# A change to a kernel

A Trainium2 kernel in raw Bass. Each change is traced through the code before it is run; then its result is given, and at the end why.

## The inputs

From the reference program:

~~~python
D_MODEL = 1024
BATCH = 1
SEQ = 256
DEPTH = 2
DEC_BATCH = 1
DEC_SEQ = 64
PAST_LEN = 256
CHUNK = 64
D_MIX = D_MODEL
CONV_DIM = D_MIX // 2
CONV_W = 3
GLA_HEADS = 4
GLA_DV = D_MIX - CONV_DIM
GLA_HEAD_V = GLA_DV // GLA_HEADS
GLA_HEAD_K = GLA_HEAD_V // 2
GLA_QK = GLA_HEADS * GLA_HEAD_K
GATE_RANK = 16
GATE_TEMP = 16.0
D_FF = 3584
N_EXPERTS = 8
TOP_K = 2
N_DENSE = (DEPTH + 1) // 2
N_MOE = DEPTH // 2
ALPHA = (2 * DEPTH) ** 0.25
BETA = (8 * DEPTH) ** -0.25
LN_EPS = 1e-5
IN_COLS = 3 * CONV_DIM + 2 * GLA_QK + 2 * GLA_DV + GATE_RANK
IN_SPLITS = (CONV_DIM, 2 * CONV_DIM, 3 * CONV_DIM, 3 * CONV_DIM + GLA_QK, 3 * CONV_DIM + 2 * GLA_QK,
             3 * CONV_DIM + 2 * GLA_QK + GLA_DV, 3 * CONV_DIM + 2 * GLA_QK + 2 * GLA_DV)
kernel_name = "hymba_conv_gla_deepnorm_stream_step"
_drawn_inputs = setup_inputs
def setup_inputs(seed: int = 0) -> dict:
    key = jax.random.key(seed)
    ks = jax.random.split(key, 24)
    f32 = jnp.float32
    def nrm(k, shape, scale):
        return jax.random.normal(k, shape, f32) * scale
    return {
        "x_prompt": nrm(ks[0], (BATCH, SEQ, D_MODEL), 1.0),
        "x_sample": nrm(ks[1], (DEC_BATCH, DEC_SEQ, D_MODEL), 1.0),
        "cache_conv": nrm(ks[2], (DEPTH, DEC_BATCH, CONV_W - 1, CONV_DIM), 1.0),
        "state_gla": nrm(ks[3], (DEPTH, DEC_BATCH, GLA_HEADS, GLA_HEAD_K, GLA_HEAD_V), 0.5),
        "ln_mix_g": 1.0 + nrm(ks[4], (DEPTH, D_MODEL), 0.02),
        "ln_mix_b": nrm(ks[5], (DEPTH, D_MODEL), 0.02),
        "w_in": nrm(ks[6], (DEPTH, D_MODEL, IN_COLS), D_MODEL ** -0.5),
        "w_alpha2": nrm(ks[7], (DEPTH, GATE_RANK, GLA_QK), GATE_RANK ** -0.5),
        "b_alpha": nrm(ks[8], (DEPTH, GLA_QK), 0.1),
        "conv_w": nrm(ks[9], (DEPTH, CONV_W, CONV_DIM), CONV_W ** -0.5),
        "gla_norm_g": 1.0 + nrm(ks[10], (DEPTH, GLA_HEAD_V), 0.02),
        "w_out": nrm(ks[11], (DEPTH, D_MIX, D_MODEL), BETA * D_MIX ** -0.5),
        "ln_ffn_g": 1.0 + nrm(ks[12], (DEPTH, D_MODEL), 0.02),
        "ln_ffn_b": nrm(ks[13], (DEPTH, D_MODEL), 0.02),
        "ffn_w_gate": nrm(ks[14], (N_DENSE, D_MODEL, D_FF), D_MODEL ** -0.5),
        "ffn_w_up": nrm(ks[15], (N_DENSE, D_MODEL, D_FF), D_MODEL ** -0.5),
        "ffn_w_down": nrm(ks[16], (N_DENSE, D_FF, D_MODEL), BETA * D_FF ** -0.5),
        "moe_router": nrm(ks[17], (N_MOE, D_MODEL, N_EXPERTS), D_MODEL ** -0.5),
        "moe_w_gate": nrm(ks[18], (N_MOE, N_EXPERTS, D_MODEL, D_FF), D_MODEL ** -0.5),
        "moe_w_up": nrm(ks[19], (N_MOE, N_EXPERTS, D_MODEL, D_FF), D_MODEL ** -0.5),
        "moe_w_down": nrm(ks[20], (N_MOE, N_EXPERTS, D_FF, D_MODEL), BETA * D_FF ** -0.5),
    }
def setup_inputs(seed=0):
    import zlib
    import numpy as np
    out = dict(_drawn_inputs(seed))
    spreads = {}
    factors = {'gla_norm_g': 6.596}
    for name, (base, spread) in spreads.items():
        noise = np.random.default_rng([zlib.crc32(name.encode()), seed]).standard_normal(out[name].shape)
        drawn = base * np.exp(spread * noise) if base else spread * noise
        out[name] = jnp.asarray(drawn.astype(out[name].dtype))
    for name, factor in factors.items():
        out[name] = (out[name] * factor).astype(out[name].dtype)
    return out
~~~

## The kernel

This version passes the check below. Parts that the changes do not touch are left out, as marked.

~~~python
from contextlib import ExitStack
import concourse.bass as bass
from concourse import mybir
F32 = mybir.dt.float32
F32R = mybir.dt.float32r
I32 = mybir.dt.int32
ALU = mybir.AluOpType
ACT = mybir.ActivationFunctionType
AXX = mybir.AxisListType.X
P = 128
UNIT = 2048
RAW = 6
SPLIT = 3
# ... lines 14 to 16 left out
def hybrid_stream_step(nc, x_prompt, x_sample, cache_conv, state_gla, ln_mix_g, ln_mix_b, w_in, w_alpha2,
# ... lines 18 to 20 left out
    DEPTH, D, IN_COLS = w_in.shape
    SEQ, DEC = x_prompt.shape[1], x_sample.shape[1]
    T = SEQ + DEC
    _, _, HEADS, DK, DV = state_gla.shape
    CONV_W, CONV = conv_w.shape[1:]
    RANK = w_alpha2.shape[1]
    F = ffn_w_gate.shape[2]
    E = moe_router.shape[2]
    ALPHA = (2 * DEPTH) ** 0.25
    GATE_TEMP = 16.0
    CHUNK = 64
    KT = D // P
    TT = -(-T // P)
# ... lines 34 to 38 left out
    CT = CONV // P
# ... lines 40 to 60 left out
    assert PER_CHUNK % RAW == 0 and PER_CHUNK % SPLIT == 0
    assert U_IN[1] == U_FFN + PER_CHUNK * FC
    MORE = 4
    BASE = E // 2 - 1
    STATIC = 2 * BASE
    SLOTS = STATIC + MORE + 2
# ... lines 67 to 79 stand in the diff
            if last and c == PC - 1:
                steps += [("down", c - 1, 0), ("T", c, 0), ("down", c - 1, 1)]
            elif c == PC - 1:
# ... lines 83 to 97 stand in the diff
            return ctx.enter_context(nc.sbuf_tensor(name, shape, dt))
        def sem(name):
            return ctx.enter_context(nc.semaphore(name))
        raw = sb("raw", [P, RAW * UNIT])
        whi = sb("whi", [P, SPLIT * UNIT], F32R)
        wlo = sb("wlo", [P, SPLIT * UNIT], F32R)
# ... lines 104 to 107 left out
        before = sb("before", [P, P])
# ... lines 109 to 121 left out
        u_mem = sb("u_mem", [P, CT * (T + 2 * (CONV_W - 1))])
# ... lines 123 to 153 left out
        v_tok = sbm("v_tok", [P, TT, HEADS * DV])
        kd_tok = sbm("kd_tok", [P, TT * HEADS * DK])
# ... lines 156 to 193 left out
        y_2 = sbx(rows_b, "y_2", [P, TT, D])
# ... lines 195 to 209 left out
        sbl("xg_rest", [P, KT * 4 * P - 2 * D])
        sg = sbl("sg", [P, 2, 512])
# ... lines 212 to 217 stand in the diff
        ident_r = sbl("ident_r", [P, P], F32R)
        ys = sbl("ys", [P, D])
# ... lines 220 to 255 left out
        sq_sums = sbl("sq_sums", [P, 2, TT])
        neg_mean = sbl("neg_mean", [P, TT])
        eps_1 = sbl("eps_1", [P, TT])
# ... lines 259 to 264 left out
        ps = [ctx.enter_context(nc.psum_tensor(f"ps{b}", [P, 512], F32)) for b in range(8)]
        raw_landed = [sem(f"raw_landed{r}") for r in range(RAW)]
        hi_ready, lo_ready, unit_used = sem("hi_ready"), sem("lo_ready"), sem("unit_used")
        prm_landed, small_landed, state_landed, half_landed = (sem(n) for n in (
            "prm_landed", "small_landed", "state_landed", "half_landed"))
        x_landed = [[sem(f"x_landed{h}_{t}") for t in range(TT)] for h in range(2)]
        const_step, const_ready = sem("const_step"), sem("const_ready")
        lr_split = sem("lr_split")
        prm_turned, prm_ready, x_turned = sem("prm_turned"), sem("prm_ready"), sem("x_turned")
        x_ready, xh_ready, xl_ready = sem("x_ready"), sem("xh_ready"), sem("xl_ready")
        tile_done = sem("tile_done")
        summed, sq_summed, squared, mean_done, msq_done, mean_sq, var_step, ln_var, rstd_ready, centered, scaled = (
            sem(n) for n in ("summed", "sq_summed", "squared", "mean_done", "msq_done", "mean_sq", "var_step", "ln_var",
                             "rstd_ready", "centered", "scaled"))
        by_layer = lambda name: [sem(f"{name}{l}") for l in range(DEPTH)]
# ... lines 280 to 287 stand in the diff
            by_layer(n) for n in ("cv_step", "y_conv", "yh_ready", "yl_ready", "r_ready"))
        col_hi, col_lo, nmr_ready, x_unit, x_norm = (sem(n) for n in ("col_hi", "col_lo", "nmr_ready", "x_unit", "x_norm"))
        tile_scaled, tile_shifted = sem("tile_scaled"), sem("tile_shifted")
        d_silu, d_hid, d_hh, d_hl, d_added = (sem(n) for n in ("d_silu", "d_hid", "d_hh", "d_hl", "d_added"))
        mean_copied, turned_in = sem("mean_copied"), sem("turned_in")
        lg_turned, cleared = sem("lg_turned"), sem("cleared")
        lg_done, xt_done, xth_ready, xtl_ready, rt_step, rt_exp, pos_done, ctl_ready = (sem(n) for n in (
            "lg_done", "xt_done", "xth_ready", "xtl_ready", "rt_step", "rt_exp", "pos_done",
            "ctl_ready"))
# ... lines 297 to 302 stand in the diff
            "y_parked", "last_parked", "rows_known", "acc_ready", "combined", "acc_hi_ready",
            "acc_lo_ready"))
        x_cleared, x_filled, slots_known, x_sent, x_back = (sem(n) for n in (
            "x_cleared", "x_filled", "slots_known", "x_sent", "x_back"))
        y_fetched = [[sem(f"y_fetched{m}_{t}") for t in range(TT)] for m in range(2)]
        gT_hi_ready = sem("gT_hi_ready")
        r_tok, sum_ready, mean_tok, mean_ready, sq_tok, ln_tok, rs_ready, z_ready = (sem(n) for n in (
            "r_tok", "sum_ready", "mean_tok", "mean_ready", "sq_tok", "ln_tok", "rs_ready", "z_ready"))
        y_ready, y_stored, stored = sem("y_ready"), sem("y_stored"), sem("stored")
# ... lines 312 to 315 left out
        def part(t, n, ring, h):
            return flat(t, n, ring)[:, UNIT // 2 * h:UNIT // 2 * h + UNIT // 2]
        def upto(n, i, per):
            return n if i is None else i * per + n
# ... lines 320 to 325 left out
        BUSY = {"x lands": 5, "x tile": 2, "first unit": 1, "norm": 4, "router norm": 15, "logits": 3, "first gather": 5}
        RT_LOGITS, RT_SEL, RT_DIFF = 2, 11, 23
        XT_ORDER = [0, 2, 4, 1, 3, 5]
# ... lines 329 to 334 stand in the diff
        EARLY = 2
        neg_mean_x = kd_tok[:, 0:T]
# ... lines 337 to 357 left out
        def _(sp):
            def load(n, src, a, i=None, per=0):
                if n >= RAW:
                    sp.wait_ge(lo_ready, upto(2 * (n - RAW + 1), i, 2 * per))
                sp.dma_start(slot(raw, n, RAW, a), src).then_inc(raw_landed[n % RAW], 16)
# ... lines 363 to 428 left out
            pairs = sp.value_load(ctl[0:1, N_AT:N_AT + 1], min_val=BASE, max_val=BASE + MORE // 2)
# ... lines 430 to 443 left out
        def _(pool):
# ... lines 445 to 478 left out
            pool.memset(v_tok[CHUNK:P, TT - 1, :], 0.0).then_inc(const_ready, 1)
# ... lines 480 to 487 left out
            for l in range(DEPTH):
# ... lines 489 to 496 left out
                if l == 0:
# ... lines 498 to 503 left out
                    pool.dma_start(y_park[fill:SLOTS * P, :], ffn_w_down[0, 0:SLOTS * P - fill, :]
                                   ).then_inc(y_parked, 16)
                    add_bias(1, o_ffn_b, 1.0)
            pool.wait_ge(unit_used, 2 * (U_OUT[1] + UNITS_OUT))
            for n, rows_of in enumerate((xt_hi[TOK[2]:P, 2, :].bitcast(F32), xt_lo[TOK[2]:P, 2, :].bitcast(F32),
                                         acc[TOK[2]:P, 2, :], gT_hi[:, T:TT * P].bitcast(F32),
                                         gT_lo[:, T:TT * P].bitcast(F32))):
# ... lines 511 to 516 stand in the diff
            def park(i, a, parked):
                pool.wait_ge(ys_ready, upto(2 * a + 3, i, 4))
                row = 2 * P * i + P * a if isinstance(i, int) else pool.snap(i * (2 * P) + a * P)
                pool.dma_start(y_park[bass.ds(row, P), :], ys[:]).then_inc(parked, 16)
# ... lines 521 to 531 left out
            def load_rows(i):
                for a in range(2):
                    row = 2 * P * i + P * a if isinstance(i, int) else pool.snap(i * (2 * P) + a * P)
                    pool.dma_start(x_rows[:, a, :], x_park[bass.ds(row, P), :]).then_inc(x_back, 16)
            def fetch(m, y):
                for t in range(TT):
                    n = TOK[t]
                    pool.indirect_dma_start(out=y[0:n, t, :], out_offset=None, in_=y_park[:, :],
                                            in_offset=bass.IndirectOffsetOnAxis(ap=row_i[0:n, m, t:t + 1], axis=0)
                                            ).then_inc(y_fetched[m][t], 16)
            park(0, 0, y_parked)
            send_rows()
# ... lines 544 to 559 stand in the diff
        @block.tensor
        def _(pe):
            def split_product(out, pairs, start, stop):
                for j, (wh, wl, hi, lo) in enumerate(pairs):
                    pe.matmul(out, wh, hi, start=start and j == 0, stop=False)
                    pe.matmul(out, wh, lo, start=False, stop=False)
                    mm = pe.matmul(out, wl, hi, start=False, stop=stop and j == len(pairs) - 1)
                return mm
            def two_tiles(n, wait_input, order=range(KT), hi=None, lo=None, wide=T, between={}):
                for j, k in enumerate(order):
# ... lines 570 to 572 left out
                    for half in range(2):
                        cols = slice(P * half, P * half + P)
                        pair = (slot(whi, n, SPLIT, KT)[:, k, cols], slot(wlo, n, SPLIT, KT)[:, k, cols],
# ... lines 576 to 640 left out
            def mixer(l):
# ... lines 642 to 648 left out
                def turn_kv():
                    pe.wait_ge(gate_dve[l], GD_KD)
                    for t in range(TT):
                        for h in range(PAIRS):
                            at = (t % 2) * 256 + P * h
# ... lines 654 to 672 stand in the diff
                            mm = pe.matmul(ps[4 + par][:, P * n:P * n + P], kg[r, pair, P * t:P * t + P],
                                           proj[r, TQ + pair, P * t:P * t + P], start=True, stop=True)
                            if n == 2 * PAIRS - 1:
                                mm.then_inc(score_done[l], 1)
# ... lines 677 to 686 left out
                def states():
                    pe.wait_ge(score_read[l], 2)
                    for n in range(PAIRS):
                        for par in range(2):
                            r = slice(DK * par, DK * par + DK)
                            mm = pe.matmul(ps[4 + par][0:DEC, CHUNK * n:CHUNK * n + CHUNK], kg[r, n, 2 * P:T],
# ... lines 693 to 699 stand in the diff
                                mm = head_state(2 * t + par, h, ps[6 + par], t * 256)
                                if t == LAST // 2 - 1 and h == HEADS - 1:
                                    mm.then_inc(ds_done[l], 1)
                    pe.wait_ge(score_read[l], 3)
                    chunk_state(LAST, ps[4], 0).then_inc(ds_done[l], 1)
                def outputs():
                    pe.wait_ge(st_step[l], ST_STEPS)
                    pe.wait_ge(score_read[l], 4)
# ... lines 708 to 776 left out
            def dense_mixer():
                def chunk(c, first=False, last=False):
# ... lines 779 to 811 left out
                    for m in range(4):
                        pairs = [(slot(whi, n, SPLIT, 4)[:, k, P * m:P * m + P],
# ... lines 814 to 828 left out
            def router():
# ... lines 830 to 853 left out
                for g in range(GATHERS):
# ... lines 855 to 857 left out
                    if g >= 2:
                        pe.wait_ge(job_read, g - 1)
                    gather(g, ps[6 + g % 2])
            def gather(g, bank):
                for kk in range(2):
                    k = 2 * g + kk
                    for n, xt in enumerate((xt_hi, xt_lo)):
                        for t in range(TT):
                            mm = pe.matmul(bank[:, 2 * P * kk:2 * P * kk + 2 * P], xt[:, t, P * k:P * k + P],
                                           pick[:, t, :, :].rearrange("p a s -> p (a s)"),
# ... lines 868 to 883 stand in the diff
                        for j in range(4):
                            k = 4 * half + j
                            if j % 2 == 0:
                                pe.wait_ge(lo_ready, upto(2 * n + j // 2 + 1, i, 2 * PER_PAIR))
                            wh, wl = slot(whi, n, SPLIT, 4)[:, j, :], slot(wlo, n, SPLIT, 4)[:, j, :]
# ... lines 889 to 894 left out
                    elif part == "down" and steps is FINAL and c == PC - 1:
                        if half == 0:
# ... lines 897 to 909 stand in the diff
                            k = 2 * half + j
                            pe.wait_ge(lo_ready, upto(2 * n + j + 1, i, 2 * PER_PAIR))
                            for hT, ws in ((hT_hi, (whi, wlo)), (hT_lo, (whi,))):
                                for w in ws:
                                    for d in range(2):
                                        mm = pe.matmul(ps[4 + d][:], hT[:, c % 2, k, :],
                                                       slot(w, n, SPLIT, 2)[:, j, 512 * d:512 * d + 512],
                                                       start=fc == 0 and k == 0 and hT is hT_hi and w is whi,
                                                       stop=fc == FC - 1 and k == 3 and hT is hT_lo)
# ... lines 919 to 925 stand in the diff
                            pe.wait_ge(m_hid, upto(c + 2, i, PC))
                            for f in range(4):
                                mm = pe.transpose(bank[:, P * f:P * f + P], hm[:, c % 2, P * f:P * f + P], ident[:])
                            mm.then_inc(job_done, 1)
                        elif part == "GT":
# ... lines 931 to 934 left out
                            mm.then_inc(job_done, 1)
                        else:
# ... lines 937 to 942 left out
                            mm.then_inc(job_done, 1)
# ... lines 944 to 950 left out
            def last_down(i, n):
                pe.wait_ge(lo_ready, upto(2 * (n + 2), i, 2 * PER_PAIR))
# ... lines 953 to 980 left out
            turned = {}
            mixer(0)
# ... lines 983 to 989 stand in the diff
            with pe.Fori(2, pairs) as i:
                pair(i, PAIR)
            pair(pairs, FINAL)
            combine()
        @block.scalar
        def _(act):
            def round_unit(n, i=None, per=0):
                act.wait_ge(raw_landed[n % RAW], upto(16 * (n // RAW + 1), i, 16 * (per // RAW)))
                if n < U_MOE:
                    if n >= SPLIT:
                        act.wait_ge(unit_used, upto(2 * (n - SPLIT + 1), i, 2 * per))
                    act.activation(flat(whi, n, SPLIT), flat(raw, n, RAW), ACT.Copy).then_inc(hi_ready, 2)
                    return
                for h in range(2):
                    act.wait_ge(unit_used, upto(2 * (n - SPLIT) + h + 1, i, 2 * per))
                    act.activation(part(whi, n, SPLIT, h), part(raw, n, RAW, h), ACT.Copy).then_inc(hi_ready, 1)
            def round_half(n, h):
                act.wait_ge(raw_landed[n % RAW], 16 * (n // RAW + 1))
                act.wait_ge(unit_used, 2 * (n - SPLIT + 1))
                act.activation(part(whi, n, SPLIT, h), part(raw, n, RAW, h), ACT.Copy).then_inc(hi_ready, 1)
# ... lines 1010 to 1012 left out
            for h, landed in enumerate((half_landed, raw_landed[0])):
                for k in range(KT // 2 * h, KT // 2 * h + KT // 2):
                    act.wait_ge(x_turned, k + 1)
                    act.activation(xh[:, k, 0:T], ps[X_BANK[k]][:, 0:T], ACT.Copy).then_inc(xh_ready, 1)
                act.wait_ge(landed, 16)
                act.activation(part(whi, 0, SPLIT, h), part(raw, 0, RAW, h), ACT.Copy).then_inc(hi_ready, 1)
            round_unit(1)
            act.wait_ge(small_landed, 16 * SMALL_LOADS)
            act.activation(w_parts[:, :, :, 0:RANK], w_lr, ACT.Copy).then_inc(lr_split, 1)
# ... lines 1022 to 1065 left out
            def mixer(l):
                def low_rank():
                    if l == 0:
                        act.wait_ge(prm_turned, 1)
                        act.activation(prm[:], ps[5][:, 0:N_PRM], ACT.Copy).then_inc(prm_ready, 1)
                    act.wait_ge(lr_done, l + 1)
                    act.activation(lrT[:], ps[4][0:LRC, 0:T], ACT.Copy).then_inc(lr_ready, 1)
# ... lines 1073 to 1090 left out
                    act.activation(gc, gc, ACT.Exp, scale=1.0 / GATE_TEMP).then_inc(gate_act[l], 1)
                def read_v():
# ... lines 1093 to 1103 stand in the diff
                def squares():
                    act.preload_act_table_set(LOG_EXP)
# ... lines 1106 to 1118 left out
                def round_y(order):
                    def run():
                        for k in order:
# ... lines 1122 to 1125 left out
                            act.activation(y_hi(k), og_tile(k), ACT.Copy).then_inc(yh_ready[l], 1)
# ... lines 1127 to 1130 left out
                if l == 0:
                    hooks[4] = [lambda: act.activation(xh[:, :, T:W], columns(), ACT.Copy).then_inc(col_hi, 1)]
# ... lines 1133 to 1172 left out
            def dense_mixer():
                def chunk(c, first=False, last=False):
                    for j in range(PER_CHUNK):
# ... lines 1176 to 1183 left out
                        for half in range(2):
# ... lines 1185 to 1191 left out
                            else:
                                act.wait_ge(d_hid, upto(2 * q + half + 1, c, 4))
                                act.activation(hh[:, 2 * q + half, :], hid[:, half, 0:T], ACT.Copy).then_inc(d_hh, 1)
# ... lines 1195 to 1205 left out
            def router():
# ... lines 1207 to 1217 left out
                for g in range(GATHERS):
                    act.wait_ge(job_done, g + 1)
# ... lines 1220 to 1227 left out
                act.activation(ident_r[:], ident[:], ACT.Copy).then_inc(ys_ready, 1)
            def hi_of_pair(g, bank):
                act.activation(xg[:, 2 * g:2 * g + 2, 0, :], bank[:].rearrange("p (k s) -> p k s", k=2), ACT.Copy
# ... lines 1231 to 1238 stand in the diff
                        if second and part == "up" and half and c in (2, 4, 6):
                            act.wait_ge(x_sent, 16 * 2 * TT)
                            act.activation(acc[:, c // 2 - 1, :], acc[:, c // 2 - 1, :], ACT.Copy, scale=ALPHA
                                           ).then_inc(acc_ready, 1)
                        if not (first and unit == 1) and (not last or unit + AHEAD <= PER_PAIR):
                            round_unit(n + AHEAD, i, PER_PAIR)
                        if part == "gate" and half:
                            act.wait_ge(unit_used, upto(2 * (n + 1), i, 2 * PER_PAIR))
                            act.wait_ge(m_hid, upto(max(0, c - 1) + 1, i, PC))
                            act.activation(sg[:, c % 2, :], ps[2 * (c % 2)][:], ACT.Silu).then_inc(m_silu, 1)
                        if last and part == "up" and half and c >= PC - TT:
                            t = c - (PC - TT)
                            act.wait_ge(combined, TT + t + 1)
                            act.activation(acc_hi[:, t, :], acc[:, t, :], ACT.Copy).then_inc(acc_hi_ready, 1)
                        if last and part == "down" and c == PC - 1 and half == 0:
                            act.preload_act_table_set(LOG_EXP)
                        if part == "down" and half and c % FC == FC - 1:
                            a = c // FC
                            if last and a:
                                for d in range(2):
                                    act.wait_ge(ys_done, d + 1)
                                    act.activation(ys_hi[:, 512 * d:512 * d + 512], ps[4 + d][:], ACT.Copy,
                                                   accum_out=ys_sums[:, d:d + 1]).then_inc(ys_hi_ready, 1)
                                continue
                            act.wait_ge(unit_used, upto(2 * (n + 1), i, 2 * PER_PAIR))
                            act.wait_ge(y_parked, upto(16 * a + 16, i, 32))
                            for d in range(2):
                                act.activation(ys[:, 512 * d:512 * d + 512], ps[4 + d][:], ACT.Copy
                                               ).then_inc(ys_ready, 1)
# ... lines 1268 to 1274 stand in the diff
                    elif part == "GT":
                        act.activation(gT_hi[:, 0:T], bank[:, 0:T], ACT.Copy).then_inc(gT_hi_ready, 1)
                    else:
                        hi_of_pair(c, bank)
            def final_norm():
                for d in range(2):
                    for t in range(TT):
# ... lines 1282 to 1285 left out
                        act.activation(hm[0:n, (TT * d + t) % 2, :], ps[OUT_BANKS[t][d]][0:n, :], ACT.Square,
                                       accum_out=sq_sums[0:n, d, t:t + 1]).then_inc(sq_tok, 1)
                for t in range(TT):
                    n = TOK[t]
                    act.wait_ge(sum_ready, 2 + t + 1)
                    act.activation(rs_tok[0:n, t:t + 1], eps_1[0:n, t:t + 1], ACT.Ln, bias=cst[0:n, 0:1],
# ... lines 1292 to 1294 left out
                                   ).then_inc(rs_ready, 1)
            mixer(0)
# ... lines 1297 to 1303 stand in the diff
            with act.Fori(2, pairs) as i:
                pair(i, PAIR)
            pair(pairs, FINAL)
            final_norm()
        @block.vector
        def _(dve):
            def rest_unit(n, i=None, per=0):
                if n < U_MOE:
                    dve.wait_ge(hi_ready, upto(2 * (n + 1), i, 2 * per))
                    dve.tensor_tensor(flat(wlo, n, SPLIT), flat(raw, n, RAW), flat(whi, n, SPLIT).bitcast(F32),
                                      ALU.subtract).then_inc(lo_ready, 2)
                    return
                for h in range(2):
                    dve.wait_ge(hi_ready, upto(2 * n + h + 1, i, 2 * per))
                    dve.tensor_tensor(part(wlo, n, SPLIT, h), part(raw, n, RAW, h), part(whi, n, SPLIT, h).bitcast(F32),
                                      ALU.subtract).then_inc(lo_ready, 1)
            def rest_halves(n):
                for h in range(2):
                    dve.wait_ge(hi_ready, 2 * n + h + 1)
                    dve.tensor_tensor(part(wlo, n, SPLIT, h), part(raw, n, RAW, h), part(whi, n, SPLIT, h).bitcast(F32),
                                      ALU.subtract).then_inc(lo_ready, 1)
# ... lines 1325 to 1334 left out
            def rest_of_first(h):
                dve.wait_ge(hi_ready, h + 1)
                dve.tensor_tensor(part(wlo, 0, SPLIT, h), part(raw, 0, RAW, h), part(whi, 0, SPLIT, h).bitcast(F32),
                                  ALU.subtract).then_inc(lo_ready, 1)
# ... lines 1339 to 1414 left out
            def mixer(l):
# ... lines 1416 to 1419 left out
                def log_gates():
                    dve.wait_ge(gate_act[l], 4)
                    dve.scalar_tensor_tensor(out=ga[:], in0=ga[:], scalar=0.0, in1=gc, op0=ALU.min,
                                             op1=ALU.subtract).then_inc(gate_dve[l], 1)
# ... lines 1424 to 1427 left out
                def gated_qk():
# ... lines 1429 to 1436 left out
                    dve.tensor_tensor(gc.rearrange("p h (c t) -> p h c t", t=CHUNK),
                                      b[:, :, :, CHUNK - 1:CHUNK].to_broadcast([P, PAIRS, NCH, CHUNK]), b,
                                      ALU.subtract).then_inc(gate_dve[l], 1)
                def kd():
                    dve.wait_ge(gate_act[l], 7)
# ... lines 1442 to 1451 stand in the diff
                        for t in range(2):
                            mm = dve.copy_predicated(
                                score[:, t, par::2, :], causal[:].unsqueeze(1).to_broadcast([P, 2, P]),
                                ps[4 + par][:, 256 * t:256 * t + 256].rearrange("p (h i) -> p h i", h=2))
                        mm.then_inc(score_read[l], 1)
                def state_chain():
                    for par in range(2):
                        dve.wait_ge(score_done[l], 3 + par)
# ... lines 1460 to 1463 left out
                        ).then_inc(score_read[l], 1)
# ... lines 1465 to 1470 left out
                    for c in range(1, LAST):
                        dve.wait_ge(st_step[l], done)
                        for h in range(PAIRS):
                            at = (c // 2) * 256 + DV * h
                            last = CHUNK * c + CHUNK - 1
# ... lines 1476 to 1611 left out
            def dense_mixer():
# ... lines 1613 to 1629 left out
                def chunk(c, first=False, last=False):
                    for j in range(PER_CHUNK):
# ... lines 1632 to 1648 left out
                        else:
                            for m in range(4):
                                if m == 3 or j == 4 and not last:
                                    dve.wait_ge(unit_used, upto(2 * (n + 1), c, 2 * PER_CHUNK))
                                else:
                                    dve.wait_ge(tile_done, upto(TD_FFN + 4 + m + 1 + (3 if last and j == 5 else 0), c, TD_CHUNK))
# ... lines 1655 to 1677 left out
            def router():
                n = 0
                def xt_rest(first, end):
                    for m in range(first, end):
# ... lines 1682 to 1685 left out
                        dve.tensor_tensor(xt_lo[0:TOK[t], t, cols], ps[XT_BANK[j]][0:TOK[t], :],
                                          xt_hi[0:TOK[t], t, cols].bitcast(F32), ALU.subtract).then_inc(xtl_ready, 1)
# ... lines 1688 to 1690 left out
                def step(ins):
                    nonlocal n
                    n += 1
                    ins.then_inc(rt_step, 1)
# ... lines 1695 to 1701 stand in the diff
                step(dve.tensor_copy(lgT, ps[0][0:E, 0:T]))
                assert n == RT_LOGITS
                dve.wait_ge(lg_turned, 1)
# ... lines 1705 to 1802 left out
            def rows_of_tokens(c, step):
# ... lines 1804 to 1844 left out
                elif c == 4:
                    for t in range(TT):
                        ins = dve.tensor_scalar(pick_g[:, t, :], slot_no[:], qpos[:, t, E - 1:E], comb[:, t, E - 1:E],
                                                ALU.is_equal, ALU.mult)
                    ins.then_inc(rows_known, 1)
            def combine(m, y, t):
                n = TOK[t]
                dve.wait_ge(acc_ready, 3 * TT)
                dve.wait_ge(y_fetched[m][t], 16)
                if m:
                    dve.wait_ge(combined, t + 1)
                dve.scalar_tensor_tensor(out=acc[0:n, t, :], in0=y[0:n, t, :], scalar=gate_at[0:n, m, t:t + 1],
                                         in1=acc[0:n, t, :], op0=ALU.mult, op1=ALU.add,
# ... lines 1858 to 1865 stand in the diff
                        if not (first and unit == 1) and (not last or unit + AHEAD <= PER_PAIR):
                            rest_unit(n + AHEAD, i, PER_PAIR)
                        if part == "up" and half:
                            dve.wait_ge(unit_used, upto(2 * (n + 1), i, 2 * PER_PAIR))
                            dve.wait_ge(m_silu, upto(c + 1, i, PC))
                            dve.tensor_tensor(hm[:, c % 2, :], sg[:, c % 2, :], ps[2 * (c % 2) + 1][:], ALU.mult
                                              ).then_inc(m_hid, 1)
                            if first:
                                tables(c, step)
                                rows_of_tokens(c - 8, step)
                            if last:
                                if 3 <= c < 3 + TT:
                                    combine(0, y_1, c - 3)
                                elif 9 <= c < 9 + TT:
                                    combine(1, y_2, c - 9)
                            if last and c >= PC - TT:
                                t = c - (PC - TT)
                                dve.wait_ge(acc_hi_ready, t + 1)
                                dve.tensor_tensor(acc_lo[:, t, :], acc[:, t, :], acc_hi[:, t, :].bitcast(F32), ALU.subtract
                                                  ).then_inc(acc_lo_ready, 1)
                        continue
                    bank = ps[6 + job % 2]
                    job += 1
                    if part == "T":
                        turns += 1
                        dve.wait_ge(hT_hi_ready, upto(turns, i, PC))
                        dve.tensor_tensor(hT_lo[:, c % 2, :, :].rearrange("p f s -> p (f s)"), bank[:],
                                          hT_hi[:, c % 2, :, :].rearrange("p f s -> p (f s)").bitcast(F32), ALU.subtract
                                          ).then_inc(job_read, 1)
                    elif part == "GT":
                        dve.wait_ge(gT_hi_ready, 1)
                        dve.tensor_tensor(gT_lo[:, 0:T], bank[:, 0:T], gT_hi[:, 0:T].bitcast(F32), ALU.subtract
                                          ).then_inc(job_read, 1)
                    else:
                        dve.wait_ge(xg_hi_ready, upto(GATHERS + c + 1, i, GATHERS))
                        lo_of_pair(c, bank)
            def final_norm():
# ... lines 1903 to 1923 left out
                def less_mean():
# ... lines 1925 to 1928 left out
                    dve.tensor_tensor(eps_1[:], eps_1[:], sq_sums[:, 0, :], ALU.add).then_inc(mean_ready, 1)
# ... lines 1930 to 1958 left out
                    finished(2, cols, 1)
            mixer(0)
# ... lines 1961 to 1967 stand in the diff
            with dve.Fori(2, pairs) as i:
                pair(i, PAIR, step)
            pair(pairs, FINAL, step)
# ... lines 1971 to 1974 left out
def kernel(**inputs):
# ... lines 1976 to 1980 left out
    for name in _INS:
        a = np.ascontiguousarray(inputs[name])
        arrays[f"in_{name}"] = a
        args.append(nc.dram_tensor(f"in_{name}", a.shape, mybir.dt.from_np(a.dtype), kind="ExternalInput").ap())
# ... lines 1985 to 1989 left out
    for i, shape in enumerate(shapes):
        args.append(nc.dram_tensor(f"out_{i}", shape, F32, kind="ExternalOutput").ap())
# ... lines 1992 to 1994 left out
~~~

## The check

Each version is built for the chip and then run in the instruction-level simulator with its race detector on. The run must end, and the outputs must be finite and agree with the reference within bounds. A version can fail by a data race, a semaphore race, a deadlock, NaN or inf, wrong values, a read of memory that it has not written, or a refusal by the build. The simulator fills memory that was never written with NaN and refuses most reads of bytes that still belong to an earlier tile.

## Change 1, to the kernel above

~~~diff
--- before.py
+++ after.py
@@ -67,13 +67,16 @@
     ROOM = SLOTS - STATIC
     SRC = 2 * E + 2
     PC = 2 * FC
-    def pair_steps(last):
+    TURNED = range(1, PC - 1)
+    def pair_steps(first=False, last=False):
         steps = []
         for c in range(PC):
             steps.append(("gate", c, 0))
-            if c:
+            if c == 1 or c and first:
                 steps.append(("T", c - 1, 0))
             steps.append(("gate", c, 1))
+            if c > 1 and not first:
+                steps.append(("R", c - 1, 0))
             if last and c == 6:
                 steps.append(("GT", 0, 0))
             steps += [("up", c, 0), ("up", c, 1)]
@@ -83,15 +86,22 @@
                 steps += [("X", 0, 0), ("X", 1, 0), ("down", c - 1, 0), ("T", c, 0), ("X", 2, 0),
                           ("down", c - 1, 1), ("X", 3, 0)]
             elif c:
-                steps += [("down", c - 1, 0), ("down", c - 1, 1)]
+                steps.append(("down", c - 1, 0))
+                if not first:
+                    steps.append(("Z", c, 0))
+                steps.append(("down", c - 1, 1))
         return steps + [("down", PC - 1, 0), ("down", PC - 1, 1)]
-    PAIR, FINAL = pair_steps(False), pair_steps(True)
-    UNITS = [s for s in PAIR if s[0] in ("gate", "up", "down")]
-    assert UNITS == [s for s in FINAL if s[0] in ("gate", "up", "down")]
+    def units_of(steps):
+        return [s for s in steps if s[0] in ("gate", "up", "down")]
+    def jobs_of(steps):
+        return sum(s[0] in ("T", "X", "GT") for s in steps)
+    FIRST, PAIR, FINAL = pair_steps(first=True), pair_steps(), pair_steps(last=True)
+    UNITS = units_of(PAIR)
+    assert UNITS == units_of(FINAL) == units_of(FIRST)
     PER_PAIR = len(UNITS)
-    PER_JOBS = len(PAIR) - PER_PAIR
-    LAST_JOBS = len(FINAL) - PER_PAIR
-    assert PER_PAIR % RAW == 0 and PER_PAIR % SPLIT == 0 and PER_JOBS % 2 == 0
+    PER_JOBS = jobs_of(PAIR)
+    PER_TURNS = len(TURNED)
+    assert PER_PAIR % RAW == 0 and PER_PAIR % SPLIT == 0 and PER_JOBS % 2 == 0 and jobs_of(FIRST) % 2 == 0
     ctx = ExitStack()
     with ctx:
         def sb(name, shape, dt=F32):
@@ -212,6 +222,8 @@
         hm = sbl("hm", [P, 2, 512])
         hT_hi = sbl("hT_hi", [P, 2, 4, P], F32R)
         hT_lo = sbl("hT_lo", [P, 2, 4, P], F32R)
+        hz = u_mem[:, 0:4 * P]
+        hT = u_mem[:, 4 * P:8 * P].rearrange("p (f s) -> p f s", f=4)
         pick = sbl("pick", [P, TT, 2, P], F32R)
         gT_hi = sbl("gT_hi", [P, TT * P], F32R)
         gT_lo = sbl("gT_lo", [P, TT * P], F32R)
@@ -280,8 +292,8 @@
         lr_done, lr_ready, z_done, o_read, ms_done, silu_done, rows_ready, rows_turned, rowsT_ready = (sem(n) for n in (
             "lr_done", "lr_ready", "z_done", "o_read", "ms_done", "silu_done", "rows_ready", "rows_turned", "rowsT_ready"))
         proj_ready, gate_act, gate_dve = (by_layer(n) for n in ("proj_ready", "gate_act", "gate_dve"))
-        kd_turned, v_turned, kd_read, v_read, score_done, score_read = (by_layer(n) for n in (
-            "kd_turned", "v_turned", "kd_read", "v_read", "score_done", "score_read"))
+        kd_turned, v_turned, kd_read, v_read = (sem(n) for n in ("kd_turned", "v_turned", "kd_read", "v_read"))
+        score_done, score_read = (by_layer(n) for n in ("score_done", "score_read"))
         ds_done, st_step, o_done, o_sq, ms_act, og_step = (by_layer(n) for n in (
             "ds_done", "st_step", "o_done", "o_sq", "ms_act", "og_step"))
         cv_step, y_conv, yh_ready, yl_ready, r_ready = (
@@ -297,6 +309,7 @@
         pick_ready, xg_hi_ready, gb_landed = sem("pick_ready"), sem("xg_hi_ready"), sem("gb_landed")
         job_done, job_read, m_silu, m_hid, hT_hi_ready = (sem(n) for n in (
             "job_done", "job_read", "m_silu", "m_hid", "hT_hi_ready"))
+        hz_ready, hT_copied, hT_lo_ready = sem("hz_ready"), sem("hT_copied"), sem("hT_lo_ready")
         ys_ready, ys_done, ys_hi_ready, ys_lo_ready = (sem(n) for n in (
             "ys_ready", "ys_done", "ys_hi_ready", "ys_lo_ready"))
         y_parked, last_parked, rows_known, acc_ready, combined, acc_hi_ready, acc_lo_ready = (sem(n) for n in (
@@ -329,6 +342,7 @@
         XT_BANK = {0: 6, 2: 7, 4: 3, 1: 4, 3: 5, 5: 2}
         SMALL_LOADS = 4
         GATHERS = KT // 2
+        FIRST_JOB = GATHERS + jobs_of(FIRST) - PER_JOBS
         OUT_BANKS = [(0, 1), (2, 3), (6, 7)]
         N_AT = 4
         Y_ORDER = [4, 5, 6, 7, 0, 1, 2, 3]
@@ -511,6 +525,7 @@
                 if n:
                     pool.wait_ge(cleared, n)
                 pool.memset(rows_of, 0.0).then_inc(cleared, 1)
+            pool.memset(neg_mean[:], 0.0).then_inc(hT_copied, PER_TURNS)
             pool.wait_ge(y_parked, 16)
             pool.wait_ge(ctl_ready, 1)
             pairs = pool.value_load(ctl[0:1, N_AT:N_AT + 1], min_val=BASE, max_val=BASE + MORE // 2)
@@ -544,16 +559,35 @@
             load_rows(1)
             park(0, 1, y_parked)
             pool.wait_ge(y_parked, 48)
-            with pool.Fori(1, pairs) as i:
-                park(i, 0, y_parked)
-                load_rows(pool.snap(i + 1))
+            def turn_blocks(c, i):
+                pool.wait_ge(hz_ready, upto(c, i, PER_TURNS))
+                pool.wait_ge(hT_lo_ready, upto(c - 1, i, PER_TURNS))
+                pool.nop(nofuse=True)
+                z = hz.rearrange("p (f j s) -> p f j s", f=4, j=4)
+                for j in range(4):
+                    for q in range(4):
+                        ins = pool.tensor_copy(hT[32 * j:32 * j + 32, :, 32 * q:32 * q + 32], z[32 * q:32 * q + 32, :, j, :])
+                ins.then_inc(hT_copied, 1)
+            def pair(i):
+                for c in TURNED:
+                    turn_blocks(c, i)
+                    if c == 7:
+                        park(i, 0, y_parked)
+                    if c == 8:
+                        load_rows(i + 1 if isinstance(i, int) else pool.snap(i + 1))
                 park(i, 1, y_parked)
                 pool.wait_ge(y_parked, upto(48, i, 32))
+            pair(1)
+            with pool.Fori(2, pairs) as i:
+                pair(i)
             pool.wait_ge(rows_known, 1)
             fetch(0, y_1)
-            park(pairs, 0, last_parked)
-            pool.wait_ge(last_parked, 16)
-            fetch(1, y_2)
+            for c in TURNED:
+                turn_blocks(c, pairs)
+                if c == 7:
+                    park(pairs, 0, last_parked)
+                    pool.wait_ge(last_parked, 16)
+                    fetch(1, y_2)
             for t in range(TT):
                 pool.wait_ge(y_fetched[1][t], 16)
             pool.wait_ge(stored, 16 * LAYER_STORES * DEPTH)
@@ -654,19 +688,19 @@
                             mm = pe.transpose(ps[4 + t // 2][0:TOK[t], at:at + P],
                                               proj[:, TK + h, P * t:P * t + TOK[t]], ident[:])
                         if t >= TT - 2:
-                            mm.then_inc(kd_turned[l], 1)
+                            mm.then_inc(kd_turned, 1)
                     pe.wait_ge(proj_ready[l], TV + VT)
                     for t in range(2):
                         for h in range(VT):
                             mm = pe.transpose(ps[6 + t][:, P * h:P * h + P], proj[:, TV + h, P * t:P * t + P],
                                               ident[:])
-                        mm.then_inc(v_turned[l], 1)
+                        mm.then_inc(v_turned, 1)
                 def scores():
-                    pe.wait_ge(v_read[l], 1)
+                    pe.wait_ge(v_read, 3 * l + 1)
                     for h in range(VT):
                         mm = pe.transpose(ps[6][0:DEC, P * h:P * h + P], proj[:, TV + h, 2 * P:T], ident[:])
-                    mm.then_inc(v_turned[l], 1)
-                    pe.wait_ge(kd_read[l], 2)
+                    mm.then_inc(v_turned, 1)
+                    pe.wait_ge(kd_read, 2 * l + 2)
                     for n, (t, pair) in enumerate((t, pair) for t in range(2) for pair in range(PAIRS)):
                         for par in range(2):
                             r = slice(DK * par, DK * par + DK)
@@ -693,7 +727,7 @@
                                            proj[r, TQ + n, 2 * P:T], start=True, stop=True)
                             if n == PAIRS - 1:
                                 mm.then_inc(score_done[l], 1)
-                    pe.wait_ge(v_read[l], 3)
+                    pe.wait_ge(v_read, 3 * l + 3)
                     for t in range(LAST // 2):
                         for h in range(HEADS):
                             for par in range(2):
@@ -868,16 +902,18 @@
                                            start=n == 0 and t == 0, stop=n == 1 and t == TT - 1)
                 mm.then_inc(job_done, 1)
             def pair(i, steps, first=False):
-                unit, job = 0, GATHERS
+                unit, job, per_jobs = 0, *((GATHERS, jobs_of(FIRST)) if first else (FIRST_JOB, PER_JOBS))
                 for part, c, half in steps:
                     a, fc = c // FC, c % FC
+                    if part in ("Z", "R"):
+                        continue
                     if first and (part, c, half) == ("gate", 1, 0):
                         pe.wait_ge(acc_ready, 2 * TT)
                     if part in ("gate", "up"):
                         n = U_MOE + unit
                         unit += 1
                         if part == "gate" and c == 0:
-                            pe.wait_ge(job_read, upto(GATHERS if half else GATHERS - 2, i, PER_JOBS))
+                            pe.wait_ge(job_read, upto(job if half else job - 2, i, per_jobs))
                         if half == 0 and part == "gate":
                             pe.wait_ge(m_hid, upto(max(0, c - 1) + 1, i, PC))
                         bank = ps[2 * (c % 2) + (part == "up")]
@@ -897,13 +933,16 @@
                             pe.wait_ge(m_hid, upto(PC + 1, i, PC))
                             kept(0)
                             kept(1)
-                            pe.wait_ge(job_read, upto(turned[c], i, PER_JOBS))
+                            pe.wait_ge(job_read, upto(turned[c], i, per_jobs))
                             last_down(i, U_MOE + unit)
                     elif part == "down":
                         n = U_MOE + unit
                         unit += 1
                         if half == 0:
-                            pe.wait_ge(job_read, upto(turned[c], i, PER_JOBS))
+                            if first or c not in TURNED:
+                                pe.wait_ge(job_read, upto(turned[c], i, per_jobs))
+                            else:
+                                pe.wait_ge(hT_lo_ready, upto(c, i, PER_TURNS))
                             if fc == 0:
                                 pe.wait_ge(ys_ready, upto(2 * a + 1, i, 4))
                         for j in range(2):
@@ -919,7 +958,7 @@
                             mm.then_inc(unit_used, 1)
                     else:
                         bank = ps[6 + job % 2]
-                        pe.wait_ge(job_read, upto(job - 1, i, PER_JOBS))
+                        pe.wait_ge(job_read, upto(job - 1, i, per_jobs))
                         job += 1
                         if part == "T":
                             turned[c] = job
@@ -983,7 +1022,7 @@
             dense_mixer()
             mixer(1)
             router()
-            pair(0, PAIR, first=True)
+            pair(0, FIRST, first=True)
             pe.wait_ge(ctl_ready, 1)
             pairs = pe.value_load(ctl[0:1, N_AT:N_AT + 1], min_val=BASE, max_val=BASE + MORE // 2)
             pair(1, PAIR)
@@ -1093,11 +1132,11 @@
                     if l:
                         act.wait_ge(x_filled, 16 * SLOTS)
                     for t in range(2):
-                        act.wait_ge(v_turned[l], t + 1)
-                        act.activation(v_tok[:, t, :], ps[6 + t][:], ACT.Copy).then_inc(v_read[l], 1)
+                        act.wait_ge(v_turned, 3 * l + t + 1)
+                        act.activation(v_tok[:, t, :], ps[6 + t][:], ACT.Copy).then_inc(v_read, 1)
                 def read_v_sample():
-                    act.wait_ge(v_turned[l], 3)
-                    act.activation(v_tok[0:DEC, TT - 1, :], ps[6][0:DEC, :], ACT.Copy).then_inc(v_read[l], 1)
+                    act.wait_ge(v_turned, 3 * l + 3)
+                    act.activation(v_tok[0:DEC, TT - 1, :], ps[6][0:DEC, :], ACT.Copy).then_inc(v_read, 1)
                 def silu():
                     act.wait_ge(proj_ready[l], TG + VT)
                     act.activation(proj[:, TG:TG + VT, :], proj[:, TG:TG + VT, :], ACT.Silu).then_inc(silu_done, 1)
@@ -1231,8 +1270,14 @@
                                ).then_inc(xg_hi_ready, 1)
             def pair(i, steps, first=False, second=False):
                 last = steps is FINAL
-                unit, job = 0, GATHERS
+                unit, job, per_jobs = 0, *((GATHERS, jobs_of(FIRST)) if first else (FIRST_JOB, PER_JOBS))
                 for part, c, half in steps:
+                    if part == "Z":
+                        continue
+                    if part == "R":
+                        act.wait_ge(hT_copied, upto(c, i, PER_TURNS))
+                        act.activation(hT_hi[:, c % 2, :, :], hT, ACT.Copy).then_inc(hT_hi_ready, 1)
+                        continue
                     if part in ("gate", "up", "down"):
                         n = U_MOE + unit
                         unit += 1
@@ -1268,7 +1313,7 @@
                         continue
                     bank = ps[6 + job % 2]
                     job += 1
-                    act.wait_ge(job_done, upto(job, i, PER_JOBS))
+                    act.wait_ge(job_done, upto(job, i, per_jobs))
                     if part == "T":
                         act.activation(hT_hi[:, c % 2, :, :].rearrange("p f s -> p (f s)"), bank[:], ACT.Copy
                                        ).then_inc(hT_hi_ready, 1)
@@ -1297,7 +1342,7 @@
             dense_mixer()
             mixer(1)
             router()
-            pair(0, PAIR, first=True)
+            pair(0, FIRST, first=True)
             act.wait_ge(ctl_ready, 1)
             pairs = act.value_load(ctl[0:1, N_AT:N_AT + 1], min_val=BASE, max_val=BASE + MORE // 2)
             pair(1, PAIR, second=True)
@@ -1442,10 +1487,10 @@
                     k = proj[:, TK:TK + PAIRS, :]
                     dve.tensor_tensor(k, k, gc, ALU.mult).then_inc(gate_dve[l], 1)
                 def read_kd():
-                    dve.wait_ge(kd_turned[l], 1)
-                    dve.tensor_copy(kd_tok[:, 0:512], ps[4][:]).then_inc(kd_read[l], 1)
-                    dve.wait_ge(kd_turned[l], 2)
-                    dve.tensor_copy(kd_tok[0:DEC, 512:768], ps[5][0:DEC, 0:256]).then_inc(kd_read[l], 1)
+                    dve.wait_ge(kd_turned, 2 * l + 1)
+                    dve.tensor_copy(kd_tok[:, 0:512], ps[4][:]).then_inc(kd_read, 1)
+                    dve.wait_ge(kd_turned, 2 * l + 2)
+                    dve.tensor_copy(kd_tok[0:DEC, 512:768], ps[5][0:DEC, 0:256]).then_inc(kd_read, 1)
                 def mask_scores():
                     for par in range(2):
                         dve.wait_ge(score_done[l], par + 1)
@@ -1695,7 +1740,8 @@
                     dve.wait_ge(rt_step, n)
                     return n
                 dve.wait_ge(stored, 16 * LAYER_STORES * DEPTH)
-                dve.memset(sq_sums[:], 0.0)
+                dve.memset(sq_sums[:], 0.0).then_inc(hz_ready, PER_TURNS)
+                dve.memset(eps_1[:], 0.0).then_inc(hT_lo_ready, PER_TURNS)
                 dve.memset(acc_sum[:], 0.0).then_inc(m_hid, 1)
                 step(dve.memset(lg[:], 0.0))
                 dve.wait_ge(lg_done, 1)
@@ -1858,8 +1904,19 @@
                                          accum_out=acc_sum[0:n, t:t + 1] if m else None).then_inc(combined, 1)
             def pair(i, steps, step, first=False):
                 last = steps is FINAL
-                unit, job, turns = 0, GATHERS, 0
+                unit, job, turns = 0, GATHERS if first else FIRST_JOB, 0
                 for part, c, half in steps:
+                    if part == "Z":
+                        dve.wait_ge(m_hid, upto(c + 2, i, PC))
+                        dve.wait_ge(hT_copied, upto(c - 1, i, PER_TURNS))
+                        dve.transpose(hz, hm[:, c % 2, :]).then_inc(hz_ready, 1)
+                        continue
+                    if part == "R":
+                        turns += 1
+                        dve.wait_ge(hT_hi_ready, upto(turns, i, PC))
+                        dve.tensor_tensor(hT_lo[:, c % 2, :, :], hT, hT_hi[:, c % 2, :, :].bitcast(F32), ALU.subtract
+                                          ).then_inc(hT_lo_ready, 1)
+                        continue
                     if part in ("gate", "up", "down"):
                         n = U_MOE + unit
                         unit += 1
@@ -1961,7 +2018,7 @@
             dense_mixer()
             mixer(1)
             step = router()
-            pair(0, PAIR, step, first=True)
+            pair(0, FIRST, step, first=True)
             dve.wait_ge(ctl_ready, 1)
             pairs = dve.value_load(ctl[0:1, N_AT:N_AT + 1], min_val=BASE, max_val=BASE + MORE // 2)
             pair(1, PAIR, step)
~~~

### Trace

1. Hunks in order.
- `pair_steps` gains `first`, with steps R and Z; `PER_JOBS` counts only T, X, GT; `LAST_JOBS` goes; `TURNED`, `PER_TURNS` come.
- `hz`, `hT` are views of `u_mem`.
- `kd_turned`, `v_turned`, `kd_read`, `v_read` become single semaphores; `hz_ready`, `hT_copied`, `hT_lo_ready` are new; `FIRST_JOB` is new.
- Pool: a memset of `neg_mean` adds to `hT_copied`; `turn_blocks` is new; park and load_rows move inside the turn loop.
- PE: waits for kd/v by 2l and 3l; `pair` uses `per_jobs`; down waits `hT_lo_ready`.
- ACT: R copies `hT` to `hT_hi`. DVE: Z transposes `hm`, R forms `hT_lo`; two memsets seed semaphores.

2. Step lists. F = 3584; taking 512 columns per chunk (the width of `hm`), FC = 7, PC = 14, TURNED = 1..12, PER_TURNS = 12. PAIR: T at c=1 gives T0; R at c=2..13 gives R1..R12; Z at c=1..12; T13 sits in the c=13 branch. Every chunk 0..13 is turned exactly once. Jobs in PAIR: T0, T13, four X = 6. FIRST: 14 T and 4 X = 18. GATHERS = 4, so FIRST_JOB = 4+18-6 = 16. At i=1 the base is 16+6 = 22 = 4+18, and at i=2 it is 28. Both bases are even, so `ps[6 + job % 2]` agrees on PE, ACT and DVE. The gate-0 wait `job - 2` leaves X2 and X3 outstanding, since FIRST ends X0, X1, T13, X2, X3.

3. Merged semaphores. Per layer PE increments `kd_turned` at t=1,2 (two) and `v_turned` three times. Layer 1 waits: kd 3 and 4; v 4, 5, 6; PE on `v_read` 4 and 6, `kd_read` 4. Only PE, ACT and DVE respectively increment each one, and every wait follows its layer's own increments. The counts close.

4. Seeds. All three semaphores must hold 12 for i=0, as `upto(c, 1, 12)` = 12+c. `sq_sums` memset adds 12 to `hz_ready`, `eps_1` memset 12 to `hT_lo_ready`, `neg_mean` memset 12 to `hT_copied`. Z1 in pair 1 waits `hT_copied` >= 12, Pool waits `hz_ready` >= 13 and `hT_lo_ready` >= 12, ACT waits `hT_copied` >= 13, PE down 1 waits `hT_lo_ready` >= 13. At i=2, c=12 each semaphore becomes 36. Each semaphore has one incrementing engine.

5. Does the transposition give the right layout? `dve.transpose` works on 32x32 blocks (the Trainium skill's VectorE page says blocks only): hz[32q+a, 128f+32j+s] = hm[32q+s, 128f+32j+a]. The copy sends `z[32q.., f, j, s]` to `hT[32j+a, f, 32q+s]`, so hT[32j+a, f, 32q+s] = hm[32q+s, 128f+32j+a], the full transpose PE used to make. For j=q=3 the ranges end at partition 127 and column 511. `u_mem` has 4*(320+4) = 1296 columns with CT=4; hz and hT use 1024.

6. Operand legality. Pool touches SBUF only. Inputs start at 32q and outputs at 32j, with partition in dim 0 and later dims within the row. No Pool copy reads what another Pool copy wrote: hz is from DVE. R's two DVE inputs both start at partition 0. float32 bits pass through copies unchanged.

7. Is `hT` complete when only the sixteenth copy increments `hT_copied`? The sixteen go through one FIFO queue, and completion takes all eight cores, idle ones included, by the skill's GPSIMD page. Each core therefore finished its earlier shares before answering the last.

8. Overwrites. hT by turn c: waits `hT_lo_ready` c-1; DVE R(c-1) read hT and had waited `hT_hi_ready`, so ACT had read too. hz by Z c: waits `hT_copied` c-1. hm: Z c waits `m_hid` c+2, which is one seed plus chunks 0..c. Up c+2 overwrites hm[c%2] after R c, which descends from `hz_ready` c. hT_hi[c%2] by R c: Z c follows up c's `unit_used`, later in PE order than down c-2; for c=1 that covers down 13 of the previous pair. T0 follows down 12 in PE order. hT_lo by R c has the same ancestry. R11 to T13 and T13 to R1 are ordered through PE waits.

9. hT_hi_ready counting: T0 = 1, R1 = 2, ..., R12 = 13, T13 = 14, and DVE's `turns` follows the same order, per PC = 14. In FIRST the fourteen T give the same total.

10. Deadlock? At step c ACT reaches R(c-1) after silu c. It needs Pool's turn c-1, which needs Z(c-1), issued by DVE in step c-1. DVE's own wait in Z c on `hT_copied` c-1 is already implied by R(c-1). PE down c-1 needs R(c-1), earlier in DVE's order. Pool after turn 7 sits in `park(i, 0)` for `ys_ready`; ACT writes that at down 6 half 1, in step 7, which of the turns needs only those through `hT_lo_ready` 6. Then turn 8 goes on. `load_rows` after turn 8 feeds X at c=13. In FINAL, `fetch(1, y_2)` follows turn 7; combine 1 is at c=9..11, later than park's source. No cycle is seen.

11. GT in FINAL. PE's T13 now waits on `job_read` only for `job - 1`, that is through T0, so GT's read of bank 7 is not covered by that wait. Does PE learn of it elsewhere? DVE performs GT in step 6 before R6 and all later ones; PE down 12 waits `hT_lo_ready` 12, and the wait for `turned[13]` counts past GT. Those precede `last_down`, and `m_hid` PC+1 precedes `kept`. DVE order closes it.

12. First reads. hz is written by Z before Pool, hT by all sixteen copies before ACT. As to the store DMAs, DVE passed `stored` at `16 * LAYER_STORES * DEPTH` before the router, hence before Z and, through `hz_ready`, before Pool's copies. Mixer 1's readers of `u_mem` lie a whole pair back.

13. The `neg_mean` memset: Pool has waited for `unit_used` of the last W_out unit but not for `stored`, while DVE waits for `stored` before touching its neighbour `sq_sums`. Does something live share those bytes? How `sbl` places buffers is left out, so no conflict can be shown; Pool's pads of `acc` and `gT_hi` are written at the same point. Its later users follow it through `hT_copied` >= 12. `eps_1` sits behind DVE's `stored` wait. It stays the open risk.

14. Removed `LAST_JOBS` has no printed use. No SBUF is added, and semaphores fall by one.

15. Weighing: counts, layout, overwrite orders and progress all close on printed lines. The riskiest new access is Pool's write to `hT`, closed by `pool.wait_ge(hT_lo_ready, upto(c - 1, i, PER_TURNS))`. The residual doubt is a race on the bytes of `neg_mean`. The forecast is that the version passes.

Verdict before the run: it passes the check (chance of passing: 72 in 100).

### Result

The version failed with a data race.

~~~text
RaceCondition: Serialization hazard (Pool instruction with Q7 core 2 reading SBUF partitions 32-47 then Pool instruction with Q7 core 0 reading SBUF partitions 32-47): the earlier instruction completes at semaphore $236 >= 16 and engine Pool has only waited for $236 >= 0 when the current instruction issues; two Q7 cores both reading, or both writing, the same 16 SBUF partitions at the same time can corrupt data and hang the Pool engine (seen on trn2 hardware). Make the Pool engine wait for the earlier instruction's completion before it issues the current one.
Earlier instruction:
I-2383 :  PL DMACopy out=[dt.float32@y_1_set:[[3072, 128], [1, 1024]]] in=[dt.float32@y_park_set:[[1024, 1536], [1, 1024]], dt.int32@row_i_set:[[9, 128], [1, 1]], R[Pool_last_index_2381]] queue=qPoolDynamic mode=Copy oob_is_err=True cce_op=AluOpType.bypass single_packet=False ant_dge_precooked=False  update:S[y_fetched0_0]+=16
Current instruction:
I-2398 :  PL TensorCopy out=[dt.float32@u_mem_set+544:[[1296, 32], [128, 4], [1, 32]]] in=[dt.float32@u_mem_set+41472:[[1296, 32], [128, 4], [1, 32]]] 
~~~

## Trying a fix

The message pairs I-2383, the indirect DMA of `fetch(0, y_1)`, with I-2398, a copy of the final turn 1. The DMA's `row_i` read gives partitions 32-47 to core 2. The copy's input starts at 41472 = 32*1296, and cores count from the operand's start, so core 0 takes them. $236 is `y_fetched0_0`; only DVE waits for its 16, and Pool has waited for 0. The added `turn_blocks(c, pairs)` loop set this off. `fetch(1, y_2)` before turn 8 repeats it. The reverse order is open too: turn 7 may still read when `fetch(1, y_2)` issues, since the park descends only from `hT_lo_ready` 6. Pool must wait for each fetch inside `fetch`, covering both calls, and for turn 7's `hT_copied`.

~~~diff
--- before.py
+++ after.py
@@ -555,4 +555,6 @@
                                             in_offset=bass.IndirectOffsetOnAxis(ap=row_i[0:n, m, t:t + 1], axis=0)
                                             ).then_inc(y_fetched[m][t], 16)
+                for t in range(TT):
+                    pool.wait_ge(y_fetched[m][t], 16)
             park(0, 0, y_parked)
             send_rows()
@@ -588,4 +590,5 @@
                     park(pairs, 0, last_parked)
                     pool.wait_ge(last_parked, 16)
+                    pool.wait_ge(hT_copied, upto(c, pairs, PER_TURNS))
                     fetch(1, y_2)
             for t in range(TT):
~~~

Both fetches now finish before the next turn's copies, and turn 7 finishes before the second fetch. Its count is 12 from the memset, 12 per earlier pair and 7, which is `upto(7, pairs, 12)`. Fetches need no engine to progress after issue, so no cycle arises. `fetch(0, y_1)` itself issued without complaint after turn 12. The remaining risk is a fault later in FINAL, around `GT`, `kept` or left-out buffer overlays, which the stopped run had not reached. Chance of passing: 82 in 100.

The patched version passed the check.

The run confirms that fetches and turns, so ordered, pass; the patched version was not run on a chip. It cures the fault. Pool gives up overlapping turns 1 and 8 with the fetches before them, and turn 7 with the second fetch. In the count for `hT_copied`, pair 0 adds nothing, because `FIRST` has no turns on Pool: the 12 of the memset stand in for it, and the earlier pairs that add 12 each begin at pair 1. No run tested the `hT_copied` wait alone, and no message showed the reverse pair. The later loop on `y_fetched[1][t]` is now redundant. No other printed place needs the same mend.

## Why change 1 failed

The deciding rule is the message's: two Q7 cores may not both read, or both write, the same 16 partitions at once. Here both accesses are reads, and neither depends on the other. The Trainium skill's GPSIMD page adds that program order does not order the cores. Before change 1 the printed lines put no Pool compute after either fetch, which protected both. The hazard is real on trn2, so a chip is exposed too.

The trace in hindsight. No step set `fetch` beside the new Pool copies as neighbours on one engine. Step 6 relied on "No Pool copy reads what another Pool copy wrote", which covers only dependencies between copies and leaves out conflicts between two reads. Step 7's FIFO argument holds among the sixteen copies, each of which spans 32 partitions from its own start and so uses the same two cores; it says nothing of a gather that starts at partition 0. Step 10 named `fetch(1, y_2)` after turn 7 and tested it only for progress. Step 15 then called Pool's write to `hT` the riskiest new access, while the reported fault lay in the read side of those copies. Its forecast that the version passes was false.

The `neg_mean` doubt of step 13 was not the reported fault; the patched version leaves that memset unchanged and passes, which does not settle the chip. The counts in steps 2, 4 and 14 recount correctly.

To carry over. When instructions are added to the Pool queue, compare each operand's start partition with those of the other Pool instructions that may still be running beside it, indirect DMAs and their index reads included. Where the starts shift partitions to another Q7 core, look for a wait by Pool, direct or through another engine, that follows the earlier instruction's completion, even between two reads or two writes.
